# A change to a kernel

A Trainium2 kernel in raw Bass. Each change is traced through the code before it is run; then its result is given, and at the end why.

## The inputs

From the reference program:

~~~python
D_MODEL = 1024
BATCH = 1
SEQ = 512
DEPTH = 2
N_MEM = 256
EPS = 1e-6
SC_WIDTH = D_MODEL // 2
SC_GROUPS = 8
CONV_K = 3
POOL_WIDTH = D_MODEL // 2
POOL_WINDOWS = (2, 4, 8, 16)
POOL_GROUP = POOL_WIDTH // len(POOL_WINDOWS)
EVEN_IN = 3 * SC_WIDTH + POOL_WIDTH
EVEN_MIX = SC_WIDTH + POOL_WIDTH
ML_HEADS = 4
ML_HEAD_DIM = 128
ML_WIDTH = ML_HEADS * ML_HEAD_DIM
ML_CHUNK = 64
MLA_HEADS = 8
QK_NOPE = 64
QK_ROPE = 32
V_DIM = 64
Q_LORA = 384
KV_LORA = 256
MLA_WIDTH = MLA_HEADS * V_DIM
Q_BLOCK = 128
ROPE_THETA = 10000.0
ODD_SIZES = (ML_WIDTH, ML_WIDTH, ML_WIDTH, ML_WIDTH, 2 * ML_HEADS, Q_LORA, KV_LORA, QK_ROPE)
ODD_SPLIT = tuple(int(v) for v in np.cumsum(ODD_SIZES)[:-1])
ODD_IN = sum(ODD_SIZES)
ODD_MIX = ML_WIDTH + MLA_WIDTH
XA_HEADS = 4
XA_HEAD_DIM = 128
XA_WIDTH = XA_HEADS * XA_HEAD_DIM
FFN_HIDDEN = ((8 * D_MODEL + 3 * 256 - 1) // (3 * 256)) * 256
N_EVEN = (DEPTH + 1) // 2
N_ODD = DEPTH // 2
D_MIX = D_MODEL
N_DIRS = 2
DN_HEADS = 4
DN_DK = 128
def setup_inputs(seed=0):
    out = dict(first_inputs(seed))
    for name, value in second_inputs(seed + 1).items():
        if name != "x":
            out[name + "_2"] = value
    return out
def setup_inputs(seed=0):
    import zlib
    import numpy as np
    out = dict(_drawn_inputs(seed))
    spreads = {}
    factors = {'norm_xattn_g': 4.639,
     'mem_norm_g': 3.179,
     'od_q_norm_g': 8.0,
     'od_kv_norm_g': 6.548,
     'ffn1_norm_2': 3.444,
     'dn_norm_2': 19.439,
     'hy_f_freq_2': 8.0,
     'hy_norm_2': 13.217,
     'ffn2_norm_2': 5.882,
     'final_norm_2': 8.42}
    for name, (base, spread) in spreads.items():
        noise = np.random.default_rng([zlib.crc32(name.encode()), seed]).standard_normal(out[name].shape)
        drawn = base * np.exp(spread * noise) if base else spread * noise
        out[name] = __import__('jax').numpy.asarray(drawn.astype(out[name].dtype))
    for name, factor in factors.items():
        out[name] = (out[name] * factor).astype(out[name].dtype)
    return out
~~~

## The kernel

This version passes the check below. Parts that the changes do not touch are left out, as marked.

~~~python
from contextlib import ExitStack
import numpy as np
import concourse.bass as bass
from concourse import mybir
ALU = mybir.AluOpType
ACT = mybir.ActivationFunctionType
AX = mybir.AxisListType
F32 = mybir.dt.float32
F32R = mybir.dt.float32r
P = 128
S = 512
TC = S // P
D = 1024
KD = D // P
M_MEM = 256
# ... lines 16 to 18 left out
TILES = 16
EVEN_ORDER = [3, 2, 1, 0]
# ... lines 21 to 29 left out
    def __init__(self, kind, name="", gain="", src="", dest="", out="", chunks=0, n=0, c0=0, d0=0, k0=0,
                 nb=0, kc=0, upb=1, bpu=1, scale=1.0, layer=0, step=0, half=False, whole=False, first=0, hold=False):
        self.kind, self.name = kind, name
        self.gain = gain
        self.src, self.c0 = src, c0
        self.dest, self.d0 = dest, d0
# ... lines 36 to 39 left out
        self.nb, self.kc, self.upb, self.bpu = nb, kc, upb, bpu
        self.layer, self.step = layer, step
# ... lines 42 to 49 left out
def linear(name, nblocks, kc, upb=1, bpu=1, out="fm", **kw):
# ... lines 51 to 63 left out
def schedule():
    stages = []
# ... lines 66 to 100 left out
    for st in stages:
        st.reader = reader
        if st.kind == "norm" and st.src == "X":
            reader = st
        st.plain = plain
        st.late = st.kind == "norm" and st.src == "X"
        st.fused = st.gain == "ffn1n0"
        st.own, st.early, st.turned = st.n, 0, 0
        plain += st.kind == "latent"
        if st.kind in ("norm", "rms"):
# ... lines 111 to 117 left out
        st.opens = st.kind == "linear" and prev is not None and prev.late
# ... lines 119 to 122 left out
        elif st.kind not in ("silu_qk", "rope", "net", "prep"):
# ... lines 124 to 126 left out
        st.next_unit = u
        st.u0, st.b0, st.h0, st.nrm, st.ffn = u, b, h, norms, ffns
        st.sq0, st.su0, st.sa0 = squared, summed, added
        st.paired = st.kind in ("norm", "rms") and st.src in ("X", "HY")
        st.alone = st.late and st.own == st.n
        st.nth = seen.get(st.kind, 0)
# ... lines 133 to 156 left out
    for n, st in enumerate(hyenas):
        st.nrm_hy = n
        joined = stages[stages.index(st) + 1]
        joined.joins = st
        st.joined_by = joined
    for st in stages:
        st.n_blocks = b
        st.last = st.kind == "linear" and st.u0 + st.nu == u
# ... lines 165 to 169 left out
def units_plain(w, kc=None):
    kc = w.shape[0] // P
# ... lines 172 to 182 left out
def pack_weights(t, stages):
    even = [c * P for c in EVEN_ORDER]
    units = []
    for st in stages:
# ... lines 187 to 314 left out
def hyena_constants():
# ... lines 316 to 320 left out
    feats = np.concatenate([t, np.cos(ang), -np.sin(ang)], 1).astype(f32)
# ... lines 322 to 337 left out
def const_columns():
# ... lines 339 to 345 left out
    rot = np.zeros((P, P), np.float32)
# ... lines 347 to 359 left out
def build(nc, wall, xT, memT, params, consts, pos, poolw, params2, consts2, feats, decays, mats, filters, out):
    stages, n_units = schedule()
# ... lines 362 to 366 left out
    with ctx:
# ... lines 368 to 384 left out
        def sem(name):
            return ctx.enter_context(nc.semaphore(name))
# ... lines 387 to 392 left out
        RAW = [place(f"RAW{i}", [P, TILES * P]) for i in range(2)]
        WH = [place(f"WH{i}", [P, TILES * P], F32R) for i in range(2)]
        WL = [place(f"WL{i}", [P, TILES * P], F32R) for i in range(2)]
        mem_at = top[0]
        MEM = place("MEM", [P, KD, M_MEM])
        PAR = place("PAR", [P, n_par])
        CON = place("CON", [P, n_const])
        ONES = place("ONES", [P, P])
        EPSC = place("EPSC", [P, 1])
        T = place("T", [P, 2, S])
        SQ = place("SQ", [P, 2, S])
# ... lines 404 to 423 left out
        EV_S = put("EV_S", [P, 2, S])
        EV_PD = put("EV_PD", [P, 4, S])
        POOLW = put("POOLW", [P, 4, P])
        MSQ = put("MSQ", [P, KD, M_MEM])
        put = arena(low)
        XQ = put("XQ", [P, XH, S])
# ... lines 430 to 435 left out
        OZ = put("OZ", [P, 18, S])
        MV = put("MV", [P, TC, S])
        QM = put("QM", [96, 8, S])
        KM = put("KM", [96, 8, S])
        VM = put("VM", [P, TC, S])
        LSQ = place("LSQ", [P, 2, S], at=low + 4 * S * (18 + 4 + 8))
        MPT = OZ[:, 0:5, :].rearrange("p a b -> p (a b)")
        QR = put("QR", [P, 2, S])
        MP = place("MP", [P, TC, S], at=put.at[0] - 4 * 2 * S)
        MS = place("MS", [P, 3, TC], at=put.at[0] + 4 * 2 * S)
        COS = place("COS", [P, S], at=put.at[0])
        SIN = place("SIN", [P, S], at=put.at[0] + 4 * S)
# ... lines 448 to 459 left out
        POSI = place("POSI", [P, S], mybir.dt.int32, at=low)
        ANG = place("ANG", [P, 4, S], at=low + 4 * S)
        DEST = {"XQ": XQ, "OZ": OZ, "MV": MV, "QM": QM, "KM": KM, "VM": VM, "QR": QR}
# ... lines 463 to 465 left out
        rot = CON[:, ccol["rot"][0]:ccol["rot"][0] + P]
# ... lines 467 to 475 left out
        ACC = ctx.enter_context(nc.psum_tensor("ACC", [P, 4, S], F32))
        MIX = ctx.enter_context(nc.psum_tensor("MIX", [P, 4, S], F32))
# ... lines 478 to 483 left out
        fin_var = sem("fin_var")
# ... lines 485 to 491 stand in the diff
        unit_done = sem("unit_done")
        block_done = sem("block_done")
# ... lines 494 to 496 left out
        dve_step = sem("dve_step")
# ... lines 498 to 521 left out
        mem_dve = sem("mem_dve")
# ... lines 523 to 533 stand in the diff
        ma_exp = sem("ma_exp")
# ... lines 535 to 548 left out
        ml_ssq = sem("ml_ssq")
# ... lines 550 to 556 stand in the diff
        dn_sq = sem("dn_sq")
# ... lines 558 to 593 left out
        dn_upd = sem("dn_upd")
# ... lines 595 to 601 stand in the diff
        hy_arg = sem("hy_arg")
        hy_sin = sem("hy_sin")
# ... lines 604 to 611 stand in the diff
        kf_fd = sem("kf_fd")
# ... lines 613 to 627 left out
        def periods(eng, st, body):
            n = -(-st.nb // (2 * st.bpu))
            lo = 1 if st.opens else 0
# ... lines 631 to 637 stand in the diff
                for i in range(lo, hi):
                    body(i)
            for i in range(max(hi, lo), n):
# ... lines 641 to 648 left out
        def in_period(st, i):
            per = 2 * st.bpu
            return range(min(per, st.nb - i * per) if isinstance(i, int) else per)
        hyena_out = [st for st in stages if st.joins]
        latent = [st for st in stages if st.kind == "latent"][0]
        def unit_of(st, i, j):
# ... lines 655 to 660 stand in the diff
            return MIX[:, 2, :] if h < 3 else ACC[:, 3 if after_cells % 2 == 0 else 0, :]
        def bank_order(st, n):
            turned = n % 2 and hyena_out[st.layer].b0 % 2
            return (2, 3, 0, 1) if turned else (0, 1, 2, 3)
        def causal_scores(h):
            one, two = 2 * (h % 2), 2 * (h % 2) + 1
# ... lines 667 to 669 left out
        def done_after(st, i, j):
            n, add = unit_of(st, i, (j // st.bpu + 1) * st.upb)
            return n + add
        pcol2, n_par2 = param2_columns()
        ccol2, cvals2 = const2_columns()
        PAR2 = place("PAR2", [P, n_par2], at=mem_at)
        CON2 = place("CON2", [P, cvals2.shape[1]], at=mem_at + (4 * n_par2 + 31) // 32 * 32)
# ... lines 677 to 694 left out
        WMLP = put("WMLP", [64, 192])
# ... lines 696 to 726 left out
        WF = place("WF", [P, 2, 2, S], at=x_at)
        DEC = place("DEC", [P, 4, S], at=x_at + 4 * 4 * S)
# ... lines 729 to 738 left out
        FEAT = place("FEAT", [33, S], at=(nc.sbuf_usable_end - 4 * S) // 32 * 32)
# ... lines 740 to 745 left out
        def _(sp):
            sp.dma_start(PAR[:], params).then_inc(par_landed, 16)
            sp.dma_start(RAW[0][:, 0:8 * P], wall[0:1, :, 0:8 * P]).then_inc(half_landed, 16)
            sp.dma_start(X[:, 0:2, :], xT[:, 0:2, :]).then_inc(x_landed[0], 16)
            sp.dma_start(RAW[0][:, 8 * P:], wall[0:1, :, 8 * P:]).then_inc(w_landed[0], 16)
            sp.dma_start(X[:, 2:4, :], xT[:, 2:4, :]).then_inc(x_landed[1], 16)
            sp.dma_start(X[:, 4:8, :], xT[:, 4:8, :]).then_inc(x_landed[2], 16)
            def load(st, i, j):
                n, add = unit_of(st, i, j)
                if isinstance(i, int) and n + add == 0:
                    return
# ... lines 757 to 768 stand in the diff
                    L = st.layer
                    for h in range(4):
                        sp.wait_ge(dn_at, 4 * L + h + 1)
# ... lines 772 to 776 left out
                    sp.wait_ge(blocks_sent, 512 * (L + 1))
                    sp.dma_start(BG[0:64], blocks_in[0:64]).then_inc(blocks_landed, 16)
                    sp.dma_start(BA[64:128], blocks_in[64:128]).then_inc(blocks_landed, 16)
                    sp.wait_ge(blocks_solved, L + 1)
                    sp.dma_start(blocks_out, BX[:]).then_inc(solved_sent, 16)
                    sp.wait_ge(solved_sent, 16 * (L + 1))
                    sp.wait_ge(dn_zero, 3 * L + 3)
                    for p in range(2):
                        for b in range(4):
                            rows = slice(32 * b, 32 * b + 32)
                            for d, dst in ((0, XI), (1, XIT)):
                                src = blocks_out.rearrange("(d b p m) r x -> d b p r m x", d=2, b=4, p=2)[d, b, p]
                                sp.dma_start(dst[rows, d, 8 * p:8 * p + 8, rows], src).then_inc(solved_landed[p], 16)
                if st.kind == "hyena":
                    sp.wait_ge(kf_k, 2 * st.layer + 2)
                if st.kind == "linear":
                    periods(sp, st, lambda i: [load(st, i, j) for j in range(len(in_period(st, i)) * st.upb // st.bpu)])
            for k in range(KD // 2):
                sp.wait_ge(out_ready, k + 1)
                sp.dma_start(out[:, 2 * k:2 * k + 2, :], X[:, 2 * k:2 * k + 2, :]).then_inc(out_done, 16)
            sp.wait_ge(out_done, 16 * KD // 2)
        @block.gpsimd
        def _(pool):
# ... lines 800 to 815 stand in the diff
                    pool.dma_start(FWK[:].rearrange("p a b c d -> p (a b c d)"), mats[:, 0:2048]).then_inc(kf_fwd, 16)
# ... lines 817 to 845 left out
# ... lines 846 to 863 stand in the diff
                    pool.tensor_scalar(WF[64:P, :, 1, :], WF[64:P, :, 0, :], -1.0, None, ALU.mult).then_inc(kf_grown, 1)
        @block.tensor
        def _(pe):
# ... lines 867 to 870 left out
            def keep_clock(bank, n):
                for _ in range(n):
                    pe.matmul(bank[:, 0:P], ONES[:], ONES[:], start=True, stop=True)
            def pe_linear(st):
# ... lines 875 to 877 left out
                def period(i):
# ... lines 879 to 886 left out
                    for j in in_period(st, i):
                        b = i * bpp + (st.b0 + j)
                        pair = (st.b0 + j) % 2
                        first_block = st.opens and isinstance(i, int) and i == j == 0
# ... lines 891 to 896 stand in the diff
                            slot = n % 2
                            first_unit = isinstance(i, int) and n + add == 0
                            if first_unit:
                                pe.wait_ge(half_lo, 1)
                            else:
                                pe.wait_ge(w_lo, n + add + 1)
# ... lines 903 to 947 left out
                            if j % st.bpu == st.bpu - 1:
                                last.then_inc(unit_done, 1)
                        if st.name == "od_rest" and (i, j) == (1, 0):
# ... lines 951 to 956 stand in the diff
# ... lines 957 to 1039 left out
            def pe_norm(st):
# ... lines 1041 to 1047 stand in the diff
                    sum_paired(st)
# ... lines 1049 to 1073 left out
            def memory_scale():
# ... lines 1075 to 1081 stand in the diff
                        pooled_group(at, g)
            def pooled_group(at, g):
                pe.wait_ge(pooled, at + 1)
                pe.matmul(MIX[:, g, :], POOLW[:, g, :], EV_PD[:, at, :], start=True, stop=True).then_inc(pool_ready, 1)
            def pe_xattn(st):
                o = st.nth * XH
                def scores(h):
                    if h < 2:
                        pe.wait_ge(block_done, st.b0 - 1 + h)
                    if h >= 2:
                        pe.wait_ge(xs_exp, o + h - 1)
                    for tc in range(TC):
                        dst = ACC[:, 2 * (h % 2):2 * (h % 2) + 2, :].rearrange("p a (b n) -> p (a b) n", b=2)[:, tc]
# ... lines 1095 to 1428 left out
                signal_spectrum(1, 0, (0, 1)).then_inc(hy_sp, 1)
# ... lines 1430 to 1436 stand in the diff
                    rhs, rows = T[0:64, 1, :], 64
                pe.matmul(MIX[0:64, 1, :], WMLP[0:rows, 64 * st.step:64 * st.step + 64], rhs, start=True, stop=True)\
                    .then_inc(hy_lin, 1)
            def pe_hyena(st):
# ... lines 1441 to 1471 left out
                inverse(2 * L)
# ... lines 1473 to 1489 stand in the diff
                        n = P * (tc + 1)
# ... lines 1491 to 1601 left out
            for st in stages:
                {"linear": pe_linear, "norm": pe_norm, "rms": pe_norm, "mem": lambda st: None, "latent": lambda st: None,
                 "even": pe_even, "xattn": pe_xattn, "rope": lambda st: None, "mla": pe_mla, "mlstm": pe_mlstm,
                 "net": pe_net, "prep": pe_prep, "silu_qk": lambda st: None, "delta": pe_delta, "hyena": pe_hyena}[st.kind](st)
# ... lines 1606 to 1618 stand in the diff
                        b = i * (2 * st.bpu) + (st.b0 + j)
                        pair = (st.b0 + j) % 2
                        for q in range(st.upb):
# ... lines 1622 to 1641 stand in the diff
                                act.wait_ge(unit_done, st.u0)
                                late_hi(st.feeds, c, c + 2)
                            act.wait_ge(block_done, b + 1)
                            square_pair(st.feeds, c // 2)
                        if st.name == "od_rest" and (i, j) == (0, 0):
# ... lines 1647 to 1652 stand in the diff
                        if st.out in ("conv5", "conv3"):
                            act.wait_ge(block_done, b + 1)
                            for m in range(2):
                                ch = i * 4 + (2 * (st.first + j) + m)
                                dst = DEST[st.dest][:, bass.ds(ch, 1), :].rearrange("p a n -> p (a n)")
# ... lines 1658 to 1665 left out
                        if st.out == "even" and j == 0:
                            act.wait_ge(unit_done, done_after(st, i, j))
# ... lines 1668 to 1777 left out
            def copy_turned(st, h):
# ... lines 1779 to 1782 left out
                act.activation(XPT[:, h % 2, :, :], MIX[:, 0:2, :], ACT.Copy).then_inc(xs_copied, 1)
            def act_mem(st):
                hi_chunks(st.h0, range(KD), M_MEM)
            def latent_squares():
                act.wait_ge(block_done, [st.b0 for st in stages if st.name == "od_rest"][0])
# ... lines 1788 to 1790 left out
                act.activation(T[:, 1, :], OZ[:, 2, :], ACT.Square).then_inc(sq_ready, 1)
# ... lines 1792 to 1795 left out
            def act_latent(st):
                act.wait_ge(unit_done, st.next_unit)
                act.wait_ge(norm_done, st.plain + 1)
# ... lines 1799 to 1805 stand in the diff
            def memory_root():
# ... lines 1807 to 1813 left out
            def act_prep(st):
                L = st.layer
                if st.step == 1:
                    act.wait_ge(silu_done, 2 * L + 1)
                    for m in range(4):
                        dst = SQ[:] if m == 0 else SQ6[:, 2 * m - 2:2 * m, :]
                        act.activation(dst, DQ[:, 2 * m:2 * m + 2, :], ACT.Square).then_inc(dn_sq, 1)
# ... lines 1821 to 1843 left out
            def act_delta(st):
# ... lines 1845 to 1847 left out
                def decays(h):
# ... lines 1849 to 1960 left out
            def act_hyena(st):
                L = st.layer
                for o in range(2):
                    n = 2 * L + o
                    if o:
                        for half in (1, 0):
                            act.wait_ge(hy_zt, 4 * L + 4 - half)
                            act.activation(ZT[:, 2 * half:2 * half + 2, :], MIX[:, 2 * half:2 * half + 2, :], ACT.Copy).then_inc(hy_ztc, 1)
# ... lines 1969 to 1976 left out
                split_hi(st.next_unit + 1, 0, 0)
            def act_rope(st):
                if st.step == 0:
                    return
# ... lines 1981 to 1996 stand in the diff
                                           scale=96.0 ** -0.5, accum_out=MS[:, 1, tc:tc + 1])
                        if tc == 1:
                            a.then_inc(ma_freed, 1)
                    a.then_inc(ma_exp, 1)
                    if h:
                        copy_causal(h - 1, 2)
                    if h >= 3 and h % 2:
                        hi_chunks(st.h0 + h // 2 - 1, [4 + h // 2 - 1])
                for part in range(3):
                    copy_causal(7, part)
                hi_chunks(st.h0 + 3, [7])
# ... lines 2008 to 2052 left out
            act.activation(WH[0][:, 0:8 * P], RAW[0][:, 0:8 * P], ACT.Copy).then_inc(half_hi, 1)
            for st in stages:
                {"linear": act_linear, "norm": act_norm, "rms": act_rms, "mem": act_mem, "latent": act_latent,
                 "even": act_even, "xattn": act_xattn, "rope": act_rope, "mla": act_mla, "mlstm": act_mlstm,
                 "net": act_net, "prep": act_prep, "silu_qk": act_silu_qk, "delta": act_delta, "hyena": act_hyena}[st.kind](st)
        @block.vector
# ... lines 2059 to 2067 stand in the diff
                scale = RS_OD if st.name[:3] == "od_" else RS[:]
                scale2 = scale.unsqueeze(1).to_broadcast([P, 2, S])
# ... lines 2070 to 2076 stand in the diff
                    v.wait_ge(fin_gain, 1)
# ... lines 2078 to 2084 stand in the diff
                        pair = (st.b0 + j) % 2
                        for q in range(st.upb):
                            if st.bpu == 1 or j % st.bpu == 0:
                                n, add = unit_of(st, i, j * st.upb + q if st.bpu == 1 else j // st.bpu)
                                if st.out == "conv5" or st.opens and isinstance(i, int) and i == 0:
                                    continue
                                if st.half and isinstance(i, int) and i == j == 0:
# ... lines 2092 to 2099 stand in the diff
                        if st.opens and isinstance(i, int) and i == j == 0:
                            split_lo(st.u0 + 2, 0, i)
                            v.wait_ge(scale_ready, st.norm.nrm + 1)
                            step(v.tensor_copy(scale, MIX[:, 1, :]))
                        two = ACC[:, 2 * pair:2 * pair + 2, :]
                        off = i * (2 * st.bpu) + (j + (st.first if st.out == "fm" else 0))
                        if st.out in ("conv5", "conv3"):
                            taps = (0, 1, 3, 4) if st.out == "conv5" else (0, 2)
                            mid = 2 if st.out == "conv5" else 1
                            cv = i * 2 + (12 * st.layer + (6 if st.out == "conv3" else 0) + st.first + j + 1)
# ... lines 2110 to 2116 stand in the diff
                                    ch = i * 4 + (2 * (st.first + j) + m)
                                    sh = k - mid
                                    to = slice(max(0, -sh), S - max(0, sh))
                                    fr = slice(max(0, sh), S - max(0, -sh))
                                    w = PAR2[:, bass.ds(ch + (pcol[f"{st.out}{st.layer}"][0] + 12 * k), 1)]
                                    dst = DEST[st.dest][:, bass.ds(ch, 1), to].rearrange("p a n -> p (a n)")
# ... lines 2123 to 2128 left out
                        elif st.out == "fm" and st.half and isinstance(off, int) and off == st.nb - 1:
                            v.tensor_tensor(DEST[st.dest][:, 2 * off, :], two[:, 0, :], scale, ALU.mult).then_inc(block_done, 1)
                        elif st.out == "fm" and st.scaled:
                            v.tensor_tensor(DEST[st.dest][:, bass.ds(off * 2, 2), :], two, scale2, ALU.mult).then_inc(block_done, 1)
# ... lines 2133 to 2138 left out
                        elif st.out == "fm":
                            v.tensor_copy(DEST[st.dest][:, bass.ds(off * 2, 2), :], two).then_inc(block_done, 1)
                        elif st.out == "fm_mem":
                            v.tensor_copy(XK[:, bass.ds(off * 2, 2), :], two[:, :, 0:M_MEM]).then_inc(block_done, 1)
                        elif st.out == "tm_mem":
                            v.tensor_copy(XV[:, :, bass.ds(off * 256, 256)],
                                          ACC[:, 2 * pair, :].rearrange("p (b n) -> p b n", b=2)).then_inc(block_done, 1)
                        elif st.out == "tm" and st.scaled:
                            v.tensor_tensor(DEST[st.dest][:, :, bass.ds(off * 256, 256)],
                                            two.rearrange("p a (b n) -> p (a b) n", b=2),
                                            RN[:, 4, :].unsqueeze(2).to_broadcast([P, TC, 256]), ALU.mult).then_inc(block_done, 1)
# ... lines 2150 to 2159 stand in the diff
                            if st.feeds and 2 * off < st.feeds.early:
                                v.wait_ge(block_done, b + 1)
# ... lines 2162 to 2166 left out
                        elif st.out == "ffn":
                            f = i * 2 + (st.ffn * KF + j)
                            v.tensor_tensor(SG[:], two[:, 0, :], scale, ALU.mult).then_inc(gate_ready, 1)
                            if not (isinstance(i, int) and f < 2):
                                v.wait_ge(hid_ready, f - 1)
                            v.tensor_tensor(T[:, j, :], two[:, 1, :], scale, ALU.mult).then_inc(block_done, 1)
                            v.wait_ge(block_done, b + 1)
# ... lines 2174 to 2197 left out
                        elif st.out == "even":
# ... lines 2199 to 2201 left out
                            v.tensor_tensor(EV_XB[:, i:i + 1, :], two[:, 1:2, :], one, ALU.mult).then_inc(block_done, 1)
                            v.wait_ge(block_done, b + 1)
# ... lines 2204 to 2207 left out
                                v.tensor_tensor(MSQ[:, 0:4, :], MSQ[:, 0:4, :], MSQ[:, 4:8, :], ALU.add).then_inc(mem_dve, 1)
# ... lines 2209 to 2215 stand in the diff
                    if c < n and h0 + c >= 2:
# ... lines 2217 to 2219 left out
                    if c:
                        v.wait_ge(h_hi, h0 + c)
                        v.tensor_tensor(HL[:, dests[c - 1], 0:width], T[:, (h0 + c - 1) % 2, 0:width],
                                        HH[:, dests[c - 1], 0:width], ALU.subtract).then_inc(h_ready, 1)
# ... lines 2224 to 2316 left out
            def pooled_values(at):
# ... lines 2318 to 2320 left out
                for d in range(g + 1):
                    sh = 1 << d
                    dst = EV_S[:, d % 2, :]
# ... lines 2324 to 2360 left out
            def dve_even(st):
                v.wait_ge(block_done, st.b0)
                def lo(c):
# ... lines 2364 to 2381 left out
            def dve_xattn(st):
# ... lines 2383 to 2400 left out
                def lo(c):
                    v.wait_ge(h_hi, st.h0 + c + 1)
                    v.tensor_tensor(HL[:, c, :], T[:, (st.h0 + c) % 2, :], HH[:, c, :], ALU.subtract).then_inc(h_ready, 1)
# ... lines 2404 to 2414 left out
                lo(0)
                for c in range(1, XH):
                    chunk(c)
# ... lines 2418 to 2424 stand in the diff
                    step(v.tensor_scalar(ANG[:, 1, :], ANG[:, 0, :], TURN, quarter, ALU.mult, ALU.add))
                    step(v.tensor_scalar(ANG[:, 1, :], ANG[:, 1, :], ROUND, None, ALU.add))
                    step(v.tensor_scalar(ANG[:, 1, :], ANG[:, 1, :], ROUND, None, ALU.subtract))
                    step(v.scalar_tensor_tensor(ANG[:, dst, :], ANG[:, 1, :], -PI2[0], ANG[:, 0, :], ALU.mult, ALU.add))
                    step(v.scalar_tensor_tensor(ANG[:, dst, :], ANG[:, 1, :], -PI2[1], ANG[:, dst, :], ALU.mult, ALU.add))
                    step(v.scalar_tensor_tensor(ANG[:, dst, :], ANG[:, 1, :], -PI2[2], ANG[:, dst, :], ALU.mult, ALU.add))
# ... lines 2431 to 2451 stand in the diff
                        if tc == 1:
# ... lines 2453 to 2462 left out
                def pair(c):
# ... lines 2464 to 2481 left out
            def dve_mlstm(st):
# ... lines 2483 to 2504 left out
                def statistics(part, heads):
                    v.wait_ge(ml_ssq, heads[-1] + 1)
                    cols = lambda k: cell_columns(k, heads)
# ... lines 2508 to 2603 left out
            def dve_delta(st):
# ... lines 2605 to 2696 left out
                v.tensor_tensor(GT[:, 9, 0], BETA[:, 0], ELG[:, 0], ALU.mult)
# ... lines 2698 to 2704 stand in the diff
                    decayed_filters(1, q)
# ... lines 2706 to 2850 left out
def kernel(**inputs):
# ... lines 2852 to 2854 left out
    stages, _ = schedule()
# ... lines 2856 to 2869 left out
    args = [nc.dram_tensor(n, a.shape, mybir.dt.from_np(a.dtype), kind="ExternalInput").ap() for n, a in arrays.items()]
    args.append(nc.dram_tensor("y", (P, KD, S), F32, kind="ExternalOutput").ap())
# ... lines 2872 to 2875 left out
~~~

## The check

Each version is built for the chip and then run in the instruction-level simulator with its race detector on. The run must end, and the outputs must be finite and agree with the reference within bounds. A version can fail by a data race, a semaphore race, a deadlock, NaN or inf, wrong values, a read of memory that it has not written, or a refusal by the build. The simulator fills memory that was never written with NaN and refuses most reads of bytes that still belong to an earlier tile.

## Change 1, to the kernel above

~~~diff
--- before.py
+++ after.py
@@ -485,7 +485,10 @@
         fin_root = sem("fin_root")
         half_lo = sem("half_lo")
         x_landed = [sem(f"x_landed{i}") for i in range(3)]
-        mem_landed = sem("mem_landed")
+        side_landed = sem("side_landed")
+        MEM_IN, POS_IN, PAR2_IN = 32, 48, 80
+        net_in = lambda layer: PAR2_IN + 96 * layer + 32
+        filters_in = lambda layer: PAR2_IN + 96 * layer + 96
         w_landed = [sem(f"w_landed{i}") for i in range(2)]
         w_hi = sem("w_hi")
         w_lo = sem("w_lo")
@@ -523,11 +526,11 @@
         mem_pe = sem("mem_pe")
         out_ready = sem("out_ready")
         out_done = sem("out_done")
-        pos_landed = sem("pos_landed")
         angle_ready = sem("angle_ready")
         rope_act = sem("rope_act")
         rotated = sem("rotated")
         rope_done = sem("rope_done")
+        nope_copied = sem("nope_copied")
         ma_scores = sem("ma_scores")
         ma_max = sem("ma_max")
         ma_freed = sem("ma_freed")
@@ -550,7 +553,6 @@
         ml_var = sem("ml_var")
         ml_root = sem("ml_root")
         ml_diag = sem("ml_diag")
-        par2_landed = sem("par2_landed")
         cv_center = sem("cv_center")
         cv_done = sem("cv_done")
         silu_done = sem("silu_done")
@@ -595,7 +597,6 @@
         dn_s = sem("dn_s")
         dn_o = sem("dn_o")
         dn_oc = sem("dn_oc")
-        hy_w = sem("hy_w")
         hy_m = sem("hy_m")
         hy_mi = sem("hy_mi")
         hy_lin = sem("hy_lin")
@@ -604,8 +605,6 @@
         hy_zero = sem("hy_zero")
         x_out = sem("x_out")
         x_back = sem("x_back")
-        kf_dec = sem("kf_dec")
-        kf_w = sem("kf_w")
         kf_grown = sem("kf_grown")
         kf_fwd = sem("kf_fwd")
         kf_f = sem("kf_f")
@@ -631,7 +630,7 @@
             hi = n - 1 if st.last or st.nb % (2 * st.bpu) else n
             for i in range(lo):
                 body(i)
-            if hi - lo > 2 and st.out != "even" and st.name != "od_rest":
+            if hi - lo > 2 and not unrolled(st):
                 with eng.Fori(lo, hi) as i:
                     body(i)
             else:
@@ -655,6 +654,18 @@
             return st.u0 + j, i * (2 * st.upb)
         cell_h0 = [st.h0 for st in stages if st.kind == "mlstm"][0]
         after_cells = [st.b0 for st in stages if st.name == "od_out"][0]
+        unit_tiles = []
+        for st in stages:
+            if st.kind == "linear":
+                for j in range(st.nu):
+                    unit_tiles.append(2 * (st.kc - 8 * (st.upb - 1)) if st.upb > 1 and j % st.upb == st.upb - 1 else
+                                      2 * st.kc if st.bpu == 1 and st.kc < 8 else TILES)
+        def unit_columns(n, add, st):
+            if isinstance(add, int):
+                return P * unit_tiles[n + add]
+            return P * max(unit_tiles[n:min(st.u0 + st.nu + 2, n_units):2 * st.upb])
+        nope_blocks = [b for st in stages if st.out == "nope" for b in (st.b0, st.b0 + 1)]
+        unrolled = lambda st: st.out == "even" or st.name in ("od_rest", "kv_nope", "kv_v")
         def cell_columns(k, heads):
             return LN[:, k, :].rearrange("p (c h) -> p c h", c=TC)[:, :, heads[0]:heads[-1] + 1]
         def head_sums(h):
@@ -757,12 +768,8 @@
                 if not (isinstance(i, int) and n + add < 2):
                     sp.wait_ge(w_hi, n + add - 1)
                     sp.wait_ge(w_lo, n + add - 1)
-                tiles = TILES
-                if st.upb > 1 and j % st.upb == st.upb - 1:
-                    tiles = 2 * (st.kc - 8 * (st.upb - 1))
-                elif st.bpu == 1 and st.kc < 8:
-                    tiles = 2 * st.kc
-                sp.dma_start(RAW[n % 2][:, 0:tiles * P], wall[bass.ds(n + add, 1), :, 0:tiles * P])\
+                cols = unit_tiles[n] * P
+                sp.dma_start(RAW[n % 2][:, 0:cols], wall[bass.ds(n + add, 1), :, 0:cols])\
                     .then_inc(w_landed[n % 2], 16)
             for st in stages:
                 if st.kind == "delta":
@@ -800,16 +807,16 @@
             pool.wait_ge(x_landed[1], 16)
             pool.dma_start(CON[:], consts).then_inc(con_landed, 16)
             pool.wait_ge(w_landed[1], 16)
-            pool.dma_start(MEM[:], memT).then_inc(mem_landed, 16)
-            pool.dma_start(POOLW[:], poolw).then_inc(mem_landed, 16)
+            pool.dma_start(MEM[:], memT).then_inc(side_landed, 16)
+            pool.dma_start(POOLW[:], poolw).then_inc(side_landed, 16)
             for st in stages:
                 if st.kind == "rope" and st.step == 0:
                     pool.wait_ge(block_done, st.b0)
-                    pool.dma_start(POSI[:], pos).then_inc(pos_landed, 16)
+                    pool.dma_start(POSI[:], pos).then_inc(side_landed, 16)
                 if st.kind == "linear" and st.name == "ffn1_gu":
                     pool.wait_ge(block_done, st.b0)
-                    pool.dma_start(PAR2[:], params2).then_inc(par2_landed, 16)
-                    pool.dma_start(CON2[:], consts2).then_inc(par2_landed, 16)
+                    pool.dma_start(PAR2[:], params2).then_inc(side_landed, 16)
+                    pool.dma_start(CON2[:], consts2).then_inc(side_landed, 16)
                 if st.kind == "delta":
                     l = st.layer
                     pool.wait_ge(block_done, st.b0)
@@ -846,18 +853,18 @@
                 if st.kind == "net" and st.step == 0:
                     l = st.layer
                     pool.wait_ge(block_done, st.b0 - 8)
-                    pool.dma_start(WMLP[:], filters[l][:, 0:192]).then_inc(hy_w, 16)
-                    pool.dma_start(FEAT[:], feats).then_inc(hy_w, 16)
+                    pool.dma_start(WMLP[:], filters[l][:, 0:192]).then_inc(side_landed, 16)
+                    pool.dma_start(FEAT[:], feats).then_inc(side_landed, 16)
                     pool.dma_start(x_kept, X[:]).then_inc(x_out, 16)
                     pool.wait_ge(x_out, 16 * (l + 1))
                     pool.wait_ge(h_ready, st.reader.h0 + KD)
                     pool.wait_ge(sq_ready, st.reader.sq0 + KD // 2)
                     wout = filters[l][:, 192:].rearrange("p (b o n) -> p b o n", b=2, o=2)
-                    pool.dma_start(DEC[:], decays).then_inc(kf_dec, 16)
+                    pool.dma_start(DEC[:], decays).then_inc(side_landed, 16)
                     for k in range(2):
-                        pool.dma_start(WF[0:64, :, k, :], wout[:, 0]).then_inc(kf_w, 16)
-                    pool.dma_start(WF[64:P, :, 0, :], wout[:, 1]).then_inc(kf_w, 16)
-                    pool.wait_ge(kf_w, 48 * (l + 1))
+                        pool.dma_start(WF[0:64, :, k, :], wout[:, 0]).then_inc(side_landed, 16)
+                    pool.dma_start(WF[64:P, :, 0, :], wout[:, 1]).then_inc(side_landed, 16)
+                    pool.wait_ge(side_landed, filters_in(l))
                     pool.tensor_tensor(WF[64:P, :, 0, :], WF[64:P, :, 0, :], grow[64:P].unsqueeze(1).to_broadcast([64, 2, S]), ALU.mult)\
                         .then_inc(kf_grown, 1)
                     pool.wait_ge(kf_grown, 2 * l + 1)
@@ -891,6 +898,8 @@
                         second_block = st.opens and isinstance(i, int) and i == 0 and j == 1
                         if not (isinstance(i, int) and b < 2):
                             pe.wait_ge(block_done, b - 1)
+                        if isinstance(i, int) and b - 2 in nope_blocks:
+                            pe.wait_ge(nope_copied, nope_blocks.index(b - 2) + 1)
                         for q in range(st.upb):
                             ju = j * st.upb + q if st.bpu == 1 else j // st.bpu
                             n, add = unit_of(st, i, ju)
@@ -951,6 +960,13 @@
                             latent_sums()
                         if st.name == "od_rest" and (i, j) == (2, 0):
                             latent_scales()
+                        if (st.name, j) == ("uq_nope", 1):
+                            pe.matmul(MIX[0:32, 2, :], rot[0:32, 0:32], OZ[0:32, 5, :], start=True, stop=True).then_inc(rotated, 1)
+                        if (st.name, j) == ("kv_nope", 0):
+                            pe.wait_ge(block_done, st.b0)
+                            for m in range(2):
+                                mm = pe.matmul(MIX[:, m, :], rot, QR[:, m, :], start=True, stop=True)
+                            mm.then_inc(rotated, 1)
                         if st.out == "even" and (i, j) == (2, 0):
                             memory_sums()
                         if st.out == "even" and (i, j) == (3, 0):
@@ -1041,7 +1057,7 @@
                 if st.src == "HY":
                     return
                 if st.gain == "ffn1n0":
-                    pe.wait_ge(par2_landed, 32)
+                    pe.wait_ge(side_landed, PAR2_IN)
                 if st.paired and not st.late:
                     if st.gain == "final2":
                         keep_clock(MIX[:, 2, :], 15)
@@ -1075,7 +1091,7 @@
                 pe.wait_ge(mem_dve, 2)
                 pe.matmul(MIX[:, 1, 0:M_MEM], ONES[:], DIAG[:, 0:M_MEM], start=True, stop=True).then_inc(mem_pe, 1)
             def pe_even(st):
-                pe.wait_ge(mem_landed, 32)
+                pe.wait_ge(side_landed, MEM_IN)
                 pe.wait_ge(mem_dve, 3)
                 for at, g in enumerate(EVEN_ORDER):
                     if g:
@@ -1430,7 +1446,7 @@
             def pe_net(st):
                 n = 3 * st.layer + st.step
                 if st.step == 0:
-                    pe.wait_ge(hy_w, 32 * (st.layer + 1))
+                    pe.wait_ge(side_landed, net_in(st.layer))
                     rhs, rows = FEAT[:], 33
                 else:
                     pe.wait_ge(hy_sin, n)
@@ -1473,17 +1489,16 @@
                 next_spectrum(2 * L + 1)
                 inverse(2 * L + 1)
             def pe_mla(st):
-                pe.wait_ge(block_done, st.b0)
-                for m in range(2):
-                    pe.matmul(MIX[:, m, :], rot, QR[:, m, :], start=True, stop=True).then_inc(rotated, 1)
-                pe.matmul(MIX[0:32, 2, :], rot[0:32, 0:32], OZ[0:32, 5, :], start=True, stop=True).then_inc(rotated, 1)
-                keep_clock(ACC[:, 0, :], 13)
+                assert st.b0 % 2 == 0
+                pe.wait_ge(block_done, st.b0 - 1)
+                pe.wait_ge(nope_copied, 4)
                 def scores(h):
                     if h == 0:
-                        pe.wait_ge(rope_done, 2)
-                        pe.wait_ge(rope_act, 2)
+                        pe.wait_ge(rope_act, 3)
+                    if h == 1:
+                        pe.wait_ge(block_done, st.b0)
                     if h == 4:
-                        pe.wait_ge(rope_done, 3)
+                        pe.wait_ge(rope_act, 4)
                     if h >= 2:
                         pe.wait_ge(ma_exp, h - 1)
                     for tc in (3, 2, 0, 1):
@@ -1606,13 +1621,14 @@
         @block.scalar
         def _(act):
             step = Steps(act, act_step)
-            def split_hi(n, add, i):
+            def split_hi(n, add, i, st=None):
                 if n >= n_units and isinstance(add, int):
                     return
                 act.wait_ge(w_landed[n % 2], add * 8 + 16 * (n // 2 + 1))
                 if not (isinstance(i, int) and n + add < 2):
                     act.wait_ge(unit_done, n + add - 1)
-                act.activation(WH[n % 2][:], RAW[n % 2][:], ACT.Copy).then_inc(w_hi, 1)
+                cols = unit_columns(n, add, st)
+                act.activation(WH[n % 2][:, 0:cols], RAW[n % 2][:, 0:cols], ACT.Copy).then_inc(w_hi, 1)
             def act_linear(st):
                 def period(i):
                     for j in in_period(st, i):
@@ -1622,20 +1638,20 @@
                             if st.bpu == 1 or j % st.bpu == 0:
                                 n, add = unit_of(st, i, j * st.upb + q if st.bpu == 1 else j // st.bpu)
                                 if st.out == "conv5":
-                                    split_hi(n + 2, add, i)
+                                    split_hi(n + 2, add, i, st)
                                     continue
                                 if st.half and isinstance(i, int) and i == j == 0:
                                     continue
                                 if st.opens and isinstance(i, int) and i == 0:
                                     if j == 0:
-                                        split_hi(n + 2, add, i)
+                                        split_hi(n + 2, add, i, st)
                                     continue
                                 if (st.joins or st.name == "od_out") and i == 0:
                                     if j == 0:
-                                        split_hi(n + 2, add, i)
+                                        split_hi(n + 2, add, i, st)
                                     continue
                                 if not st.hold and not (st.last and isinstance(i, int) and n + add + 1 >= n_units):
-                                    split_hi(n + 1, add, i)
+                                    split_hi(n + 1, add, i, st)
                         if st.feeds and b < st.b0 + st.nb - 1:
                             c = 2 * (b - st.b0)
                             if c < st.feeds.early:
@@ -1647,6 +1663,14 @@
                             latent_squares()
                         if st.name == "od_rest" and (i, j) == (1, 1):
                             latent_roots()
+                        if (st.name, j) == ("kv_nope", 1):
+                            key_roped()
+                        if st.name == "kv_v":
+                            query_roped(j)
+                        if st.out == "nope":
+                            act.wait_ge(unit_done, done_after(st, i, j))
+                            dst = DEST[st.dest][0:64, 4 * j:4 * j + 4, :].rearrange("p (m e) n -> p m e n", e=2)
+                            act.activation(dst[:, :, 1, :], ACC[64:128, 2 * pair:2 * pair + 2, :], ACT.Copy).then_inc(nope_copied, 1)
                         if st.out == "ffn":
                             act.wait_ge(gate_ready, i * 2 + (st.ffn * KF + j + 1))
                             act.activation(SG[:], SG[:], ACT.Silu).then_inc(silu_ready, 1)
@@ -1799,7 +1823,7 @@
                 for c in range(5):
                     act.activation(HH[:, c, :], OZ[:, c, :], ACT.Copy).then_inc(h_hi, 1)
             def memory_squares():
-                act.wait_ge(mem_landed, 32)
+                act.wait_ge(side_landed, MEM_IN)
                 for half in range(2):
                     a = act.activation(MSQ[:, 4 * half:4 * half + 4, :], MEM[:, 4 * half:4 * half + 4, :], ACT.Square)
                 a.then_inc(mem_act, 1)
@@ -1981,16 +2005,20 @@
                 act.wait_ge(angle_ready, 2)
                 act.activation(SIN[:], ANG[:, 2, :], ACT.Sin)
                 act.activation(COS[:], ANG[:, 3, :], ACT.Sin).then_inc(rope_act, 1)
-            def act_mla(st):
+            def key_roped():
                 act.wait_ge(rope_done, 1)
                 act.activation(KM[64:96, :, :], SQ[0:32, 0, :].unsqueeze(1).to_broadcast([32, 8, S]), ACT.Copy).then_inc(rope_act, 1)
+            def query_roped(m):
+                act.wait_ge(rope_done, m + 2)
+                for j in range(4):
+                    a = act.activation(QM[64:96, 4 * m + j, :], QR[32 * j:32 * j + 32, m, :], ACT.Copy)
+                a.then_inc(rope_act, 1)
+            def act_mla(st):
                 for h in range(8):
                     if h:
                         copy_causal(h - 1, 0)
                         copy_causal(h - 1, 1)
                         act.wait_ge(ma_turned, 3 * h)
-                    else:
-                        act.wait_ge(rope_done, 3)
                     act.wait_ge(ma_max, h + 1)
                     for tc in (1, 3, 2, 0):
                         a = act.activation(MP[:, tc, 0:P * (tc + 1)], causal_scores(h)[tc], ACT.Exp, bias=MS[:, 0, tc:tc + 1],
@@ -2059,9 +2087,10 @@
         def _(v):
             step = Steps(v, dve_step)
             fin = Steps(v, fin_step)
-            def split_lo(n, add, i):
+            def split_lo(n, add, i, st=None):
                 v.wait_ge(w_hi, n + add + 1)
-                v.tensor_tensor(WL[n % 2][:], RAW[n % 2][:], WH[n % 2][:], ALU.subtract).then_inc(w_lo, 1)
+                cols = unit_columns(n, add, st)
+                v.tensor_tensor(WL[n % 2][:, 0:cols], RAW[n % 2][:, 0:cols], WH[n % 2][:, 0:cols], ALU.subtract).then_inc(w_lo, 1)
             def dve_linear(st):
                 per = {"ffn": 2, "even": 7, "conv5": 14, "conv3": 6}.get(st.out, 0)
                 n0 = step.n + st.opens
@@ -2070,7 +2099,7 @@
                 if st.name == "od_in":
                     v.wait_ge(rope_act, 1)
                 if st.feeds and st.feeds.fused:
-                    v.wait_ge(par2_landed, 32)
+                    v.wait_ge(side_landed, PAR2_IN)
                     final, second = PAR[:, pcol["final"][0]:pcol["final"][0] + KD], PAR2[:, pcol["ffn1n0"][0]:pcol["ffn1n0"][0] + KD]
                     v.tensor_tensor(FG[:, 1, :], final, final, ALU.mult)
                     v.tensor_tensor(FG[:, 0, :], final, second, ALU.mult).then_inc(fin_gain, 1)
@@ -2078,7 +2107,7 @@
                 if st.name[0] == "b" and st.name[2:] == "out":
                     v.wait_ge(x_back, 16 * (int(st.name[1]) + 1))
                 def period(i):
-                    if not (st.opens and isinstance(i, int) and i == 0) and st.out != "even" and st.name != "od_rest":
+                    if not (st.opens and isinstance(i, int) and i == 0) and not unrolled(st):
                         step.n = i * per + n0
                     for j in in_period(st, i):
                         b = i * (2 * st.bpu) + (st.b0 + j)
@@ -2092,8 +2121,14 @@
                                     continue
                                 if (st.joins or st.name == "od_out") and i == 0 and j == 0:
                                     continue
+                                if st.name == "kv_v" and j == 1:
+                                    continue
                                 if not st.hold and not (st.last and isinstance(i, int) and n + add + 1 >= n_units):
-                                    split_lo(n + 1, add, i)
+                                    split_lo(n + 1, add, i, st)
+                        if (st.name, j) == ("kv_nope", 0):
+                            key_rope()
+                        if (st.name, j) in (("kv_nope", 1), ("kv_v", 0)):
+                            query_rope(int(st.name == "kv_v"))
                         if st.feeds and b >= st.b0 + 2 and not (st.bpu == 2 and j == 3):
                             add_pair(st.feeds, b - st.b0 - 1)
                         v.wait_ge(unit_done, done_after(st, i, j))
@@ -2110,7 +2145,7 @@
                             v.tensor_tensor(CVT[:, j], two, scale2, ALU.mult).then_inc(block_done, 1)
                             if st.out == "conv5" and i * 2 + j:
                                 n, add = unit_of(st, i, j)
-                                split_lo(n + 2, add, i)
+                                split_lo(n + 2, add, i, st)
                             v.wait_ge(cv_center, cv)
                             for k in taps:
                                 for m in range(2):
@@ -2150,10 +2185,11 @@
                         elif st.out == "tm":
                             v.tensor_copy(DEST[st.dest][:, :, bass.ds(off * 256, 256)],
                                           two.rearrange("p a (b n) -> p (a b) n", b=2)).then_inc(block_done, 1)
+                            if st.name == "kv_v" and j == 1:
+                                split_lo(st.u0 + st.nu, 0, i)
                         elif st.out == "nope":
                             dst = DEST[st.dest][0:64, 4 * off:4 * off + 4, :].rearrange("p (m e) n -> p m e n", e=2)
-                            v.tensor_copy(dst[:, :, 0, :], two[0:64])
-                            v.tensor_copy(dst[:, :, 1, :], two[64:128]).then_inc(block_done, 1)
+                            v.tensor_copy(dst[:, :, 0, :], two[0:64]).then_inc(block_done, 1)
                         elif st.out == "resid":
                             x2 = X[:, bass.ds(off * 2, 2), :]
                             v.scalar_tensor_tensor(x2, two, st.scale, x2, ALU.mult, ALU.add).then_inc(block_done, 1)
@@ -2209,7 +2245,7 @@
                             if i == 2:
                                 memory_diagonal()
                 periods(v, st, period)
-                if st.out != "even" and st.name != "od_rest":
+                if not unrolled(st):
                     step.n = n0 + per * st.nb // (2 * st.bpu)
             def chunks(h0, n, produce, dests, width=S):
                 for c in range(n + 1):
@@ -2418,7 +2454,7 @@
                     lo(c)
             def dve_rope(st):
                 if st.step == 0:
-                    v.wait_ge(pos_landed, 16)
+                    v.wait_ge(side_landed, POS_IN)
                     step(v.tensor_copy(ANG[:, 0, :], POSI[:]))
                     step(v.tensor_scalar(ANG[:, 0, :], ANG[:, 0, :], freq, None, ALU.mult))
                 for dst, quarter in [((2, 0.0), (3, 0.25))[st.step]]:
@@ -2431,21 +2467,18 @@
                     step(v.tensor_scalar(ANG[:, dst, :], ANG[:, dst, :], quarter * 2 * np.pi, PI_IN, ALU.add, ALU.min))
                     step(v.tensor_scalar(ANG[:, dst, :], ANG[:, dst, :], -PI_IN, None, ALU.max))
                 v.tensor_copy(RN[:, 5, 0:1], EPSC[:]).then_inc(angle_ready, 1)
-            def dve_mla(st):
+            def key_rope():
                 v.wait_ge(rope_act, 1)
-                v.wait_ge(rotated, 3)
+                v.wait_ge(rotated, 1)
                 step(v.tensor_tensor(T[0:32, 0, :], OZ[0:32, 5, :], COS[0:32, :], ALU.mult))
                 step(v.tensor_tensor(T[0:32, 1, :], MIX[0:32, 2, :], SIN[0:32, :], ALU.mult))
                 v.tensor_tensor(SQ[0:32, 0, :], T[0:32, 0, :], T[0:32, 1, :], ALU.add).then_inc(rope_done, 1)
-                v.wait_ge(rope_done, 1)
-                for m in range(2):
-                    step(v.tensor_tensor(T[:, 0, :], QR[:, m, :], COS[:], ALU.mult))
-                    step(v.tensor_tensor(T[:, 1, :], MIX[:, m, :], SIN[:], ALU.mult))
-                    for j in range(4):
-                        r = slice(32 * j, 32 * j + 32)
-                        a = v.tensor_tensor(QM[64:96, 4 * m + j, :], T[r, 0, :], T[r, 1, :], ALU.add)
-                    a.then_inc(rope_done, 1)
-                    v.wait_ge(rope_done, m + 2)
+            def query_rope(m):
+                v.wait_ge(rotated, 2)
+                step(v.tensor_tensor(T[:, 0, :], QR[:, m, :], COS[:], ALU.mult))
+                step(v.tensor_tensor(T[:, 1, :], MIX[:, m, :], SIN[:], ALU.mult))
+                v.tensor_tensor(QR[:, m, :], T[:, 0, :], T[:, 1, :], ALU.add).then_inc(rope_done, 1)
+            def dve_mla(st):
                 def maximum(h):
                     v.wait_ge(ma_scores, 2 * h + 1)
                     for tc in (3, 2, 0, 1):
@@ -2698,7 +2731,7 @@
                 v.tensor_tensor(GT[:, 9, 1], BETA[:, 1, ::-1], ELG[:, 1, ::-1], ALU.mult)
                 v.tensor_copy(GT[:, 10, 0], EL[:, 0])
                 step(v.tensor_copy(GT[:, 10, 1], EL[:, 1, ::-1]))
-                v.wait_ge(kf_dec, 16 * (L + 1))
+                v.wait_ge(side_landed, filters_in(L))
                 for q in range(4):
                     decayed_filters(0, q)
                 for q in range(4):
~~~

### Trace

1. Hunks in order.
- `mem_landed`, `pos_landed`, `par2_landed`, `hy_w`, `kf_dec` and `kf_w` become one `side_landed`, with thresholds 32, 48, 80, `net_in`, `filters_in`. `nope_copied` is added.
- `periods`: the exclusion becomes `unrolled(st)`.
- `unit_tiles` and `unit_columns` limit RAW/WH/WL columns; `load` uses the table.
- Pool: every side DMA increments `side_landed`.
- PE: waits `nope_copied` for block b-2. Rotations move into uq_nope (MIX bank 2) and kv_nope (MIX banks 0, 1). Net, norm, even and mla waits change; one `keep_clock` goes.
- ACT: narrower splits, `key_roped`, `query_roped`, and the upper half of each nope block out of ACC.
- DVE: narrower splits, `key_rope`, `query_rope` (T, SQ, QR), a deferred `split_lo` in kv_v, new waits.

2. Columns. For kc = 2 or 3 with `bpu == 1`, the table gives 4 or 6 tiles, the count the old `load` moved. With upb = 3 and kc = 22, the last unit has 2*(22-16) = 12 tiles. In a loop the unit steps by `2 * st.upb`, and the slice `n : u0+nu+2 : 2*upb` takes all of those units, with the maximum covering all. An integer n past the end returns in `split_hi` before the lookup. WH and WL therefore cover each loaded unit. Closed.

3. Blocks of the latent projections. Does PE overwrite an ACC pair before both readers finish? DVE reads `two[0:64]` and increments `block_done`; ACT reads `ACC[64:128, ...]` and increments `nope_copied`. PE waits both for b-2: `block_done, b - 1` and `nope_blocks.index(b - 2) + 1`. The list holds four blocks, giving 1, 2, 3, 4. The last two are checked at kv_v. DVE and ACT can read one bank together, but in quadrants 0-1 against 2-3; the Trainium skill's PSUM page measures different quadrants of a bank as clean. Closed.

4. Rotations, with counts. PE after uq_nope j=1: `rotated` 1 from `OZ[0:32, 5, :]`. PE in kv_nope j=0 waits `block_done, st.b0`, so the preceding blocks including QR are out, then `rotated` 2. DVE kv_nope j=0: `key_rope` waits 1, gives `rope_done` 1. DVE kv_nope j=1: `query_rope(0)` waits 2, gives 2. DVE kv_v j=0: `query_rope(1)` gives 3. ACT kv_nope j=1 waits 1, kv_v j=0 waits 2, kv_v j=1 waits 3; `rope_act` goes 2, 3, 4. Each producer sits earlier than or independently of its consumer, so no cycle appears.

5. Deferred split. kv_v j=0 splits u0+1 before the copy; j=1 skips, then `split_lo(st.u0 + st.nu, 0, i)` follows the copy. ACT's matching `split_hi` waits for `w_landed` and for `unit_done` u0+nu-1, the latter satisfied by unit j=0. The same number of `w_lo` increments results, provided kv_v takes the unscaled `tm` branch; `act_latent` copies OZ after `norm_done`, which fits an unscaled projection. The schedule's flags are left out.

6. mla start. Even b0 means the last kv_v block lies in banks 2, 3. `scores(0)` uses banks 0, 1, guarded by `block_done, st.b0 - 1`; h=1 waits `st.b0`. QM rows 64:96 for heads 0-3 need `rope_act` 3, for heads 4-7 need 4. KM rows need 2. All present. MIX bank 1 is last read by `query_rope(1)`; before the first Exp, ACT has executed `wait rope_done 3`, and turning needs that Exp. Closed.

7. MP starts at QR and covers QR, COS and SIN. Does Exp overwrite QR too early? DVE's use ends at `rope_done` 3, and ACT waits that in `query_roped(1)`. ACT's own read of QR[:, 1] precedes its Exp in a queue the skill calls strict FIFO, a write after read only. Likewise T in `query_rope` is rewritten after DVE's own earlier read, where the old code had `v.wait_ge(rope_done, 1)` and `m + 2`. The skill warns of read-after-write; it does not say that a later write overtakes an earlier read. This stays a small doubt.

8. `step.n`. kv_nope and kv_v now take steps; `per` is 0 for them, and `unrolled` stops the reset at both the period start and the end. Closed.

9. Totals of `side_landed`: MEM and POOLW 32; POSI 48; PAR2 and CON2 80; WMLP and FEAT 112; DEC, two WF copies and the third WF 176. Layer 1 gives 208 and 272. The constants match `net_in` 112, 208 and `filters_in` 176, 272.

10. Can other increments meet each threshold? 32: POSI waits for a block_done of the rope stage, and PE passes `MEM_IN` in `pe_even` before later blocks, given rope lies after even; the reuse of the low arena suggests this, the schedule is left out. 48 and 80: the next DMAs are gated by blocks that follow the waiters in DVE's and PE's own order. 176: Pool itself waits before going on, and every DMA then counted is required. Closed.

11. 112 is different. Pool issues
`pool.dma_start(WMLP...).then_inc(side_landed, 16)` and FEAT likewise, then waits `x_out`, `h_ready, st.reader.h0 + KD` and `sq_ready`. None of these waits on `side_landed`. It then issues DEC and three WF transfers on the same semaphore. PE waits `side_landed, net_in(0)` = 112 only in `pe_net`. Is DEC held behind PE's wait? The reader is an earlier norm of X, whose h and squares are finished before the projection ends; nothing made by `pe_net` gates DEC. Unless `x_out` orders them, up to six transfers can count together: from 80, DEC 16 and one WF 16 would also make 112, with WMLP and FEAT adding nothing.

12. Does `x_out` order them? On SWDGE all 16 engines post an increment, and the Trainium skill's DMA page says the increment is a strongly ordered write after earlier writes of that engine. That argues for actual completion of WMLP and FEAT before `x_out` is full. The same page nonetheless gives a transfer's own full semaphore as the ordering an author has, and warns of two transfers in flight sharing one semaphore. No explicit wait on `side_landed` stands between the WMLP/FEAT transfers and the DEC/WF transfers. The earlier version kept `hy_w` apart from `kf_dec` and `kf_w`, so its waits each took a whole total. For layer 1, 208 has the same form.

13. Weighing. The rope move, the ACC split and the column limits hold together. The foremost fault is the intermediate threshold 112 on a semaphore with later DMAs already allowed in flight; it would be reported as a wait different increments can meet. It depends on whether the separate `x_out` completion counts as ordering. The T and QR reuse ranks below it. The forecast is a semaphore race at `pe_net`, with considerable room for a pass.

Verdict before the run: it fails with a semaphore race (chance of passing: 46 in 100).

### Result

The version failed with a data race.

~~~text
RaceCondition: Single-core race (core 0)
WRITE(T_63) without proper synchronization with prior op READ(T_63) which is DVE instruction #480, but this WRITE is only synchronized with DVE instructions through #479.
Prior Instruction I-16927 : DVE TensorTensor wait:S[dve_step]>=154 out=[dt.float32@SQ_64_set:[[1024, 32], [1, 512]]] in=[dt.float32@T_63_set:[[1024, 32], [1, 512]], dt.float32@T_63_set+512:[[1024, 32], [1, 512]]] op=AluOpType.add  update:S[rope_done]++1
Current Instruction I-16933 : DVE TensorTensor wait:S[rotated]>=2 out=[dt.float32@T_63_set:[[1024, 128], [1, 512]]] in=[dt.float32@QR_95_set:[[1024, 128], [1, 512]], dt.float32@COS_98_set:[[512, 128], [1, 512]]] op=AluOpType.mult  update:S[dve_step]++1
~~~

## Trying a fix

Step 7 named this T reuse. DVE #480, I-16927, is the add in `key_rope`, counted by `rope_done`; I-16933 opens `query_rope(0)` after only `rotated` 2. The repair restores the `rope_done` waits, covers the matching QR reuse on ACT, and also orders step 11's 112.

~~~diff
--- before.py
+++ after.py
@@ -858,4 +858,5 @@
                     pool.dma_start(x_kept, X[:]).then_inc(x_out, 16)
                     pool.wait_ge(x_out, 16 * (l + 1))
+                    pool.wait_ge(side_landed, net_in(l))
                     pool.wait_ge(h_ready, st.reader.h0 + KD)
                     pool.wait_ge(sq_ready, st.reader.sq0 + KD // 2)
@@ -2020,4 +2021,6 @@
                         copy_causal(h - 1, 1)
                         act.wait_ge(ma_turned, 3 * h)
+                    else:
+                        act.wait_ge(rope_act, 4)
                     act.wait_ge(ma_max, h + 1)
                     for tc in (1, 3, 2, 0):
@@ -2476,4 +2479,5 @@
             def query_rope(m):
                 v.wait_ge(rotated, 2)
+                v.wait_ge(rope_done, m + 1)
                 step(v.tensor_tensor(T[:, 0, :], QR[:, m, :], COS[:], ALU.mult))
                 step(v.tensor_tensor(T[:, 1, :], MIX[:, m, :], SIN[:], ALU.mult))
~~~

`rope_done` 1 and 2 complete the add that last read T before each `query_rope`. `rope_act` 4 completes ACT's QR copies before the first Exp writes MP over them. Pool's wait for `net_in(l)` puts DEC and WF after the WMLP and FEAT increments. All producers come earlier in their queues, so no cycle appears. The remaining risk is a hidden fault in left-out lines, such as the earlier readers of MIX or the branch of kv_v. Chance of passing: 80 in 100.

The patched version passed the check.

The pass confirms that the T race is cured; the patched version was not run on a chip. The QR wait was not tested alone. The message names only T, and Pool already waits for `x_out` before DEC.

## Why change 1 failed

The message states the deciding rule for two DVE instructions: a write needs synchronization with the prior read even on the same engine. Before the change, `v.wait_ge(rope_done, 1)` and `v.wait_ge(rope_done, m + 2)` in `dve_mla` protected T.

Harm on a chip is unlikely (not run). The Trainium skill calls DVE's queue strict FIFO, and its measured stale cases are read after write; here the copy of `two[0:64]` also stands between.

The trace in hindsight. Step 7 met the pair and the dropped waits, then left them as "a small doubt". It assumed that program order on DVE, and on ACT for QR under MP, satisfies the race detector. Listing what DVE waits on between the key add and `query_rope(0)`, with no `rope_done` among it, would have shown the fault. Step 4 checked only producers against consumers, never the reuse of T.

Steps 11 to 13 put the fault at `net_in`. The failing run named T instead, and the patched version cannot settle `net_in`, because it adds Pool's wait there. On a chip the strongly ordered increment that step 12 cites likely makes 112 sound, because Pool waits for the full `x_out` of a DMA issued after WMLP and FEAT, before DEC. The order within one ring alone does not show this, since a later write is not ordered there after an earlier write. Step 13 ranked this point above the reuse of T. Its statement that the rope move holds together is false, because the move dropped the `rope_done` waits on DVE.

To carry over. When a block is split into helpers called at different places, list every wait the old block held and, for each scratch tile rewritten, find the completion wait that covers its last reader, even on the same engine.
